# A change to a kernel

A Trainium2 kernel in raw Bass. Each change is traced through the code before it is run; then its result is given, and at the end why.

## The inputs

From the reference program:

~~~python
D_MODEL = 2048
BATCH = 1
SEQ = 256
DEPTH = 1
DEC_BATCH = 1
DEC_SEQ = 64
PAST_LEN = 128
CHUNK = 64
WINDOW = 128
WIN_CHUNKS = WINDOW // CHUNK
HEAD_DIM = 64
ATTN_WIDTH = D_MODEL // 2
N_Q_HEADS = ATTN_WIDTH // HEAD_DIM
N_KV_HEADS = N_Q_HEADS // 4
GQA_GROUP = N_Q_HEADS // N_KV_HEADS
KV_WIDTH = N_KV_HEADS * HEAD_DIM
POOL_WINDOWS = (2, 4, 8, 16)
N_POOL_GROUPS = len(POOL_WINDOWS)
POOL_WIDTH = D_MODEL - ATTN_WIDTH
POOL_GROUP_WIDTH = POOL_WIDTH // N_POOL_GROUPS
POOL_HIST = max(POOL_WINDOWS) - 1
D_FF = 4 * D_MODEL
PLE_DIM = 256
IN_WIDTH = ATTN_WIDTH + 2 * KV_WIDTH + POOL_WIDTH + 2 * D_MODEL
NORM_EPS = 1e-6
MASK_VALUE = -1e30
kernel_name = "chunk_causal_swa_sink_pool_hybrid_step"
_drawn_inputs = setup_inputs
def setup_inputs(seed: int = 0) -> dict:
    key = jax.random.key(seed)
    ks = jax.random.split(key, 24)
    nrm = lambda k, shape, s=1.0: (jax.random.normal(k, shape, jnp.float32) * s)
    gain = lambda k, shape: 1.0 + 0.1 * jax.random.normal(k, shape, jnp.float32)
    return {
        'x_prompt': nrm(ks[0], (BATCH, SEQ, D_MODEL)),
        'x_sample': nrm(ks[1], (DEC_BATCH, DEC_SEQ, D_MODEL)),
        'cache_k': nrm(ks[2], (DEPTH, DEC_BATCH, WINDOW, N_KV_HEADS, HEAD_DIM)),
        'cache_v': nrm(ks[3], (DEPTH, DEC_BATCH, WINDOW, N_KV_HEADS, HEAD_DIM)),
        'state_pool': nrm(ks[4], (DEPTH, DEC_BATCH, POOL_HIST, POOL_WIDTH)),
        'p_prompt': nrm(ks[5], (DEPTH, BATCH, SEQ, PLE_DIM)),
        'p_sample': nrm(ks[6], (DEPTH, DEC_BATCH, DEC_SEQ, PLE_DIM)),
        'g_mix': gain(ks[7], (DEPTH, D_MODEL)),
        'w_in': nrm(ks[8], (DEPTH, D_MODEL, IN_WIDTH), D_MODEL ** -0.5),
        'attn_sinks': nrm(ks[9], (DEPTH, N_Q_HEADS), 0.5),
        'w_branch_a': nrm(ks[10], (DEPTH, ATTN_WIDTH, D_MODEL), ATTN_WIDTH ** -0.5),
        'pool_group_w': nrm(ks[11], (DEPTH, N_POOL_GROUPS, POOL_GROUP_WIDTH, POOL_GROUP_WIDTH), POOL_GROUP_WIDTH ** -0.5),
        'pool_scale': gain(ks[12], (DEPTH, POOL_WIDTH)),
        'w_branch_b': nrm(ks[13], (DEPTH, POOL_WIDTH, D_MODEL), POOL_WIDTH ** -0.5),
        'w_out': nrm(ks[14], (DEPTH, D_MODEL, D_MODEL), D_MODEL ** -0.5),
        'g_mlp': gain(ks[15], (DEPTH, D_MODEL)),
        'w_up': nrm(ks[16], (DEPTH, D_MODEL, D_FF), D_MODEL ** -0.5),
        'w_down': nrm(ks[17], (DEPTH, D_FF, D_MODEL), D_FF ** -0.5),
        'g_ple': gain(ks[18], (DEPTH, D_MODEL)),
        'w_ple_gate': nrm(ks[19], (DEPTH, D_MODEL, D_MODEL), D_MODEL ** -0.5),
        'w_ple_proj': nrm(ks[20], (DEPTH, PLE_DIM, D_MODEL), PLE_DIM ** -0.5),
        'g_ple_post': gain(ks[21], (DEPTH, D_MODEL)),
        'g_final': gain(ks[22], (D_MODEL,)),
    }
def setup_inputs(seed=0):
    import zlib
    import numpy as np
    out = dict(_drawn_inputs(seed))
    spreads = {}
    factors = {'attn_sinks': 8.0, 'g_ple': 4.642}
    for name, (base, spread) in spreads.items():
        noise = np.random.default_rng([zlib.crc32(name.encode()), seed]).standard_normal(out[name].shape)
        drawn = base * np.exp(spread * noise) if base else spread * noise
        out[name] = __import__('jax').numpy.asarray(drawn.astype(out[name].dtype))
    for name, factor in factors.items():
        out[name] = (out[name] * factor).astype(out[name].dtype)
    return out
~~~

## The kernel

This version passes the check below. Parts that the changes do not touch are left out, as marked.

~~~python
from contextlib import ExitStack, contextmanager
import concourse.bass as bass
from concourse import mybir
ALU = mybir.AluOpType
ACT = mybir.ActivationFunctionType
AX = mybir.AxisListType
F32 = mybir.dt.float32
F32R = mybir.dt.float32r
P = 128
D = 2048
SEQ, DEC = 256, 64
T = DEC + SEQ
CHUNK = 64
HD = 64
NH, NKV = 16, 4
FF = 4 * D
PLE = 256
POOL_W = (16, 8, 4, 2)
HIST = max(POOL_W) - 1
EPS = 1e-6
MASK = -1e30
KD = D // P
KA = KD // 2
KP = PLE // P
NPAIR = NKV * HD // P
QPP = KA // NPAIR
FB = 4
KF = FF // P // FB
TILES = 16
UNIT = TILES * P
HALF = UNIT // 2
RAW = 4
SPLIT = 4
BANKS = 4
AHEAD = 2
SPLIT_AFTER = 4
U_FIRST = 0
U_KV = U_FIRST + 1
U_Q = U_KV + 2 * NPAIR
U_U = U_Q + KA
U_POOL = U_U + KA
U_MIX = U_POOL + 1
MIX = 6
U_OUT = U_MIX + KA * MIX
U_P0 = U_OUT + KD
U_MLP = U_P0 + 1
U_LAST = U_MLP + (FB - 1) * 2 * KF
U_GATE = U_LAST + 2 * KF
UNITS = U_GATE + KD
C_U = U_U - U_KV
C_POOL = C_U + KA
C_MIX = C_POOL + KA
C_OUT = C_MIX + KA * 8
C_P0 = C_OUT + KD
C_MLP = C_P0 + KD // 2
C_LAST = C_MLP + (FB - 1) * 2 * KF
C_GATE = C_LAST + 2 * KF
assert RAW == 4 and not any(c % BANKS for c in (C_U, C_POOL, C_MIX, C_OUT, C_P0, C_MLP, C_LAST, C_GATE))
STORED_FIRST = U_LAST - 1
def stored(u):
    return STORED_FIRST if u == U_FIRST else u - 1 if u < U_LAST else u
KX = 3 * CHUNK + SEQ
NB = T // CHUNK
KEYS = 2 * CHUNK
def window(b):
    return 0 if b == 0 else CHUNK * (b + 1)
PL = 2 * HIST + T
PL_S, PL_P = HIST, 2 * HIST + DEC
GROUPS = [(b, p) for p in range(NPAIR) for b in range(NB)]
NG = len(GROUPS)
STEPS = NG + 3
PAIR = QPP * CHUNK
assert PAIR == QPP // 2 * KEYS and NG % 2 == 0
U_STEP = U_Q + QPP
assert U_STEP + STEPS - 1 == U_POOL
DOUBLINGS = [POOL_W[c * P * len(POOL_W) // (KA * P)].bit_length() - 1 for c in range(KA)]
C_OWN = KA // 2
DOUBLED = [sum(DOUBLINGS[:c + 1]) for c in range(KA)]
@contextmanager
def fours(eng, first, end):
    with eng.Fori(0, (end - first) // 4, 1) as k:
        yield k * 4 + first
LAST_BLOCKS = (0, P, T - P)
LAST_NEW = (0, P, 2 * P)
NL = len(LAST_BLOCKS)
X_PARTS = 8
HALVED = 3
WARM = 8
FIRST_PIECES = (0, HALF // 2, HALF)
SUM_AT = 12
LAST = KD - 1
LAST_HALVES = ((0, T // 2), (T // 2, T))
Y_PARTS = ((0, T // 2), (T // 2, T), (T, 2 * T), *((c * T, (c + 2) * T) for c in range(2, KD, 2)))
def small_ready(eng, used, full, u, n, o):
    if o % 4 == 3:
        eng.wait_ge(used, 2 * u + o // 4 + 1)
    else:
        eng.wait_ge(full, 6 * n + 3 * (o // 4) + o % 4 + 1)
def encoder_step(nc, x, cache_k, cache_v, hist, p_in, weights, gains, post_scale, sinks, alibi,
                 inv_count, ident_in, y, kv_prompt, kv_sample, pool_out):
    ctx = ExitStack()
    with ctx:
        def sb(name, cols, dt=F32, on=ctx):
            return on.enter_context(nc.sbuf_tensor(name, [P, cols], dt))
        def psum(name):
            return ctx.enter_context(nc.psum_tensor(name, [P, 512], F32))
        def sem(name):
            return ctx.enter_context(nc.semaphore(name))
# ... lines 109 to 117 left out
        with ExitStack() as early:
# ... lines 119 to 122 left out
            prob_t = sb("prob_t", 2 * QPP * P, F32, early)
            odd_sum = prob_t[:, 0:T]
            mx, neg, rs, es, rec = (sb(n, NG * QPP, F32, early) for n in ("mx", "neg", "rs", "es", "rec"))
        xb_hi, xb_lo = sb("xb_hi", KD * T, F32R), sb("xb_lo", KD * T, F32R)
        with ExitStack() as first:
            p_first = sb("p_first", KP * T, F32, first)
            e_sq_first = sb("e_sq_first", T, F32, first)
        with ExitStack() as early:
            a_hi, a_lo = sb("a_hi", KA * T, F32R, early), sb("a_lo", KA * T, F32R, early)
            with ExitStack() as earlier:
                q = sb("q", KA * T, F32, earlier)
            b_hi, b_lo = sb("b_hi", KA * T, F32R, early), sb("b_lo", KA * T, F32R, early)
        e = sb("e", KD * T)
        p_raw = sb("p_raw", KP * T)
        p_hi, p_lo = sb("p_hi", KP * T, F32R), sb("p_lo", KP * T, F32R)
        e_sq = sb("e_sq", T)
        last_var, last_r = sb("last_var", NL), sb("last_r", NL)
        part_hi, part_lo, ones_r = sb("part_hi", T, F32R), sb("part_lo", T, F32R), sb("ones_r", P, F32R)
        sb("unused", 4 * KA * T - KD * T - 3 * KP * T - T - 2 * T - P - NL * 2)
        with ExitStack() as early:
            pline = sb("pline", 2 * PL, F32, early)
            pacc = sb("pacc", 2 * PL, F32, early)
            pfix = sb("pfix", HIST, F32, early)
            icnt = sb("icnt", len(POOL_W) * HIST, F32, early)
            hst = sb("hst", KA * HIST, F32, early)
            tail = sb("tail", KA * 2 * HIST, F32, early)
        sg = sb("sg", 4 * T)
        ple = sb("ple", T)
        re = sb("re", T)
        tv = sb("tv", 2 * T)
        sq = sb("sq", 2 * T)
        sumsq, esum = sb("sumsq", T), sb("esum", T)
        r = sb("r", T)
        ones, ident = sb("ones", P), sb("ident", P)
        g_all = sb("g_all", 5 * KD)
        G_MIX, G_MLP, G_PLE, G_POST, G_FIN = range(5)
        pscale = sb("pscale", KA)
        sink, sink_in = sb("sink", KA), sb("sink_in", 2 * KA)
        def gain(g, c):
            return g_all[:, bass.ds(g * KD + c, 1)]
        def tt(c):
            return bass.ds(c * T, T)
        def duo(t, parity):
            return t[:, parity * T:(parity + 1) * T]
        def x_square(c):
            return duo(tv if c & 2 else sq, c % 2)
        acc = [psum(f"acc{i}") for i in range(BANKS)]
        sm_ps = ctx.enter_context(nc.psum_tensor("sm_ps", [P, 2 * 512], F32))
# ... lines 171 to 174 left out
        spill = nc.dram_tensor("e_spill", (P, KA * T), F32, kind="Internal").ap()
        sums = (m_ps, s_ps)
        pool_spare = {4: s_ps, 5: m_ps}
        embed_spare = {4: t_ps, 5: o_ps, 6: m_ps}
# ... lines 179 to 186 left out
        x_in = [sem(f"x_in{i}") for i in range(X_PARTS)]
        p_in_first = [sem(f"p_in_first{k}") for k in range(KP)]
        warm, warmed = sem("warm"), sem("warmed")
        ev_dve, ev_act = sem("ev_dve"), sem("ev_act")
        spilled, e_back = sem("spilled"), sem("e_back")
        gains_in, const_in = sem("gains_in"), sem("const_in")
        kv_cache = sem("kv_cache")
        h_in = sem("h_in")
        p_loaded = sem("p_loaded")
        out_small = sem("out_small")
        y_out = sem("y_out")
        fill = sem("fill")
        xh, xl = sem("xh"), sem("xl")
        xs = sem("xs")
        xadd, xodd = sem("xadd"), sem("xodd")
        n_mm = sem("n_mm")
        n_var = sem("n_var")
        part_h, part_l = sem("part_h"), sem("part_l")
        n_first = sem("n_first")
        n_std = sem("n_std")
        n_r = sem("n_r")
        v_tr, v_copy = sem("v_tr"), sem("v_copy")
        sink_done = sem("sink_done")
        line_a = sem("line_a")
        line_s = sem("line_s")
        dbl = sem("dbl")
        p_d = sem("p_d")
        ph, pl = sem("ph"), sem("pl")
# ... lines 215 to 240 left out
        CONSTS = 16 * (8 + 4 * NPAIR)
        block = ctx.enter_context(nc.Block())
        @block.sync
        def _(sp):
            def load(u, stored_at, slot):
                nc.sync.dma_start(raw[:, slot * UNIT:(slot + 1) * UNIT],
                                  weights[bass.ds(stored_at * P, P), :]).then_inc(raw_in[slot], 16)
            def load_part(u, a, z, done):
                at = stored(u) * P
                nc.sync.dma_start(raw[:, u * UNIT + a:u * UNIT + z], weights[at:at + P, a:z]).then_inc(done, 16)
            def load_x(i):
                n = KD * T // X_PARTS
                nc.sync.dma_start(h[:, i * n:(i + 1) * n], x[:, i * n:(i + 1) * n]).then_inc(x_in[i], 16)
            for a, z, done in zip(FIRST_PIECES, (*FIRST_PIECES[1:], UNIT), (quarter_in, first_in[0], raw_in[0])):
                load_part(U_FIRST, a, z, done)
            load_x(0)
            load_x(1)
            load_part(1, 0, HALF, first_in[1])
            for i in range(2, 5):
                load_x(i)
            load_part(1, HALF, UNIT, raw_in[1])
            for i in range(5, X_PARTS):
                load_x(i)
            load_part(2, 0, HALF, first_in[2])
            load_part(2, HALF, UNIT, raw_in[2])
            for dst, src in ((pscale, post_scale), (icnt, inv_count), (ident, ident_in), (hst, hist)):
                nc.sync.dma_start(dst[:, :], src).then_inc(const_in, 16)
            load(3, stored(3), 3)
            for n in range(4 * NPAIR):
                p, side, odd = n // 4, n // 2 % 2, n % 2
                to, of = (slice(h * CHUNK, (h + 1) * CHUNK) for h in (odd, side))
                at, half = p * QPP, QPP // 2
                nc.sync.dma_start(
                    bias[to, (at + side * half) * KEYS:(at + (side + 1) * half) * KEYS].rearrange(
                        "t (c k) -> t c k", c=half),
                    alibi[of, at * KEYS:(at + QPP) * KEYS].rearrange(
                        "t (c o k) -> t c o k", c=half, o=2)[:, :, odd, :]).then_inc(const_in, 16)
            for n in range(4):
                side, odd = divmod(n, 2)
                to, of = (slice(h * CHUNK, (h + 1) * CHUNK) for h in (odd, side))
                nc.sync.dma_start(sink_in[to, side * KA:(side + 1) * KA], sinks[of, :]).then_inc(const_in, 16)
            sp.wait_ge(used, 2)
            load(RAW, stored(RAW), 0)
            for u in range(RAW + 1, 2 * RAW):
                sp.wait_ge(lo_done, 2 * (u - RAW))
                load(u, stored(u), u % RAW)
            sp.wait_ge(ev_dve, KA // 2)
            sp.wait_ge(ev_act, KA // 2)
            nc.sync.dma_start(spill, e_first[:, :]).then_inc(spilled, 16)
            tail_at = U_LAST - (U_LAST - RAW) % RAW
            with fours(sp, 2 * RAW, tail_at) as u:
                for s in range(RAW):
                    sp.wait_ge(lo_done, 2 * u + (2 * s - 2 * RAW))
                    load(u + s, u + (s - 1), s)
            for u in range(tail_at, U_LAST):
                sp.wait_ge(lo_done, 2 * (u - RAW))
                load(u, stored(u), u % RAW)
            with fours(sp, U_LAST, UNITS) as u:
                for s in range(RAW):
                    sp.wait_ge(lo_done, 2 * u + (2 * s - 2 * RAW))
                    load(u + s, u + s, (U_LAST + s) % RAW)
        @block.gpsimd
        def _(pool):
            nc.gpsimd.memset(odd_sum, 0.0).then_inc(xodd, 1)
            for n in range(KD // 2):
                pool.wait_ge(xs, 2 * n + 2)
                pool.wait_ge(xodd, n + 1)
                nc.gpsimd.tensor_tensor(odd_sum, odd_sum, x_square(2 * n + 1), ALU.add).then_inc(xodd, 1)
            pool.wait_ge(xodd, KD // 2 + 1)
            def embedding_square(n, src, square):
                if n:
                    pool.wait_ge(e_add, n)
                nc.gpsimd.tensor_tensor(square[:, :], src, src, ALU.mult).then_inc(e_s, 1)
                pool.wait_ge(e_s, n + 1)
                nc.gpsimd.tensor_tensor(esum[:, :], esum[:, :], square[:, :], ALU.add).then_inc(e_add, 1)
            pool.wait_ge(ml, 2)
            pool.wait_ge(taken, U_Q - U_KV)
            for c in range(KA):
                if c % 2:
                    pool.wait_ge(ev_act, c // 2 + 1)
                else:
                    pool.wait_ge(ev_dve, c // 2 + 1)
                embedding_square(c, e_first[:, tt(c)], e_sq_first)
            pool.wait_ge(const_in, CONSTS)
            for n in range(4):
                if n:
                    pool.wait_ge(sink_done, n)
                side, odd = divmod(n, 2)
                rows = slice(odd * CHUNK, (odd + 1) * CHUNK)
                nc.gpsimd.tensor_copy(
                    sink[rows, :].rearrange("t (p s c) -> t p s c", p=NPAIR, s=2)[:, :, side, :],
                    sink_in[rows, side * KA:(side + 1) * KA].rearrange("t (p c o) -> t p c o", p=NPAIR, o=2)[:, :, :, odd]
                ).then_inc(sink_done, 1)
            def probabilities(g):
                pool.wait_ge(at_r, g + 1)
                pg = prob[:, (g % 3) * QPP * KEYS:(g % 3 + 1) * QPP * KEYS].rearrange("p (c k) -> p c k", c=QPP)
                of = rec[:, g * QPP:(g + 1) * QPP].unsqueeze(2).broadcast_to([P, QPP, KEYS])
                nc.gpsimd.tensor_tensor(pg, pg, of, ALU.mult).then_inc(at_p, 1)
            pool.wait_ge(sink_done, 4)
            for g in range(U_U - U_STEP - 1):
                probabilities(g)
            n = 0
            for c in range(KA):
# ... lines 344 to 347 left out
                src = pline[:, (c % 2) * PL:(c % 2 + 1) * PL]
                pool.wait_ge(line_a, c + 1)
                pool.wait_ge(taken, C_U + c + 1)
                for k in range(DOUBLINGS[c]):
                    s = 1 << k
                    if k == 0 and c >= 2:
                        pool.wait_ge(p_d, 2 * c - 2)
                    if k == 1 and c:
                        pool.wait_ge(p_d, 2 * c)
                    dst = pacc[:, (n % 2) * PL:(n % 2 + 1) * PL]
                    if n:
                        pool.wait_ge(dbl, n)
                    nc.gpsimd.tensor_tensor(dst[:, 2 * s - 1:PL], src[:, 2 * s - 1:PL], src[:, s - 1:PL - s],
                                            ALU.add).then_inc(dbl, 1)
                    n += 1
                    src = dst
                    if k == min(2, DOUBLINGS[c]) - 1 and U_U - U_STEP - 1 + c < NG:
                        probabilities(U_U - U_STEP - 1 + c)
            for c in range(KA):
                pool.wait_ge(taken, C_P0 + c + 1)
                embedding_square(KA + c, e[:, tt(c)], e_sq)
        @block.tensor
        def _(pe):
            def unit(u, parity, chunk, bank, depth, x_hi, x_lo, moving=None, ready=None, inner=False, spare={}):
                for t in range(TILES):
# ... lines 373 to 389 left out
                    elif inner and k == depth - 1:
                        mm.then_inc(full, 1)
            def partition_sum(n, *sources):
                if n >= 2:
                    pe.wait_ge(n_var, n - 1)
                for i, src in enumerate(sources):
                    mm = nc.tensor.matmul(sums[n % 2][:, 0:T], ones[:, :], src,
                                          start=i == 0, stop=i == len(sources) - 1)
                mm.then_inc(n_mm, 1)
            def split_sum(n):
                pe.wait_ge(part_l, n)
                pe.wait_ge(n_var, n - 1)
                for i, part in enumerate((part_hi, part_lo)):
                    mm = nc.tensor.matmul(sums[n % 2][:, 0:T], ones_r[:, :], part[:, :], start=i == 0, stop=i == 1)
                mm.then_inc(n_mm, 1)
            def step(i):
                if 0 <= i - 2 < NG:
# ... lines 407 to 414 left out
                if i % 2 == 0 and i < NG:
# ... lines 416 to 419 left out
                    for g in (i, i + 1):
                        b, p = GROUPS[g]
                        if b == 0:
                            pe.wait_ge(taken, U_Q - U_KV + (p + 1) * QPP)
                        kc = p * KX + window(b)
                        for c in range(QPP // 2):
# ... lines 426 to 451 left out
            for t in range(TILES):
                o, k = divmod(t, KP)
                if t * P in FIRST_PIECES:
                    pe.wait_ge((quarter_in, first_in[0], raw_in[0])[FIRST_PIECES.index(t * P)], 16)
                if t < KP:
                    pe.wait_ge(p_in_first[k], 16)
                mm = nc.tensor.matmul(first_bank[o][:, 0:T], raw[:, t * P:(t + 1) * P], p_first[:, tt(k)],
                                      start=k == 0, stop=k == KP - 1)
                if t % 8 == 7:
                    mm.then_inc(used, 1)
                elif k == KP - 1:
                    mm.then_inc(full, 1)
            pe.wait_ge(ev_dve, 2)
            pe.wait_ge(ev_act, 2)
            for u in range(U_KV, U_STEP):
                unit(u, u % 2, u - U_KV, (u - U_KV) % BANKS, KD, xa_hi, xa_lo,
                     ready=(lambda o, k: pe.wait_ge(xl, k + 1)) if u == U_KV else None)
                if u == U_KV + 2:
                    pe.wait_ge(ev_act, KA // 2)
                    pe.wait_ge(xadd, KD // 2)
                    pe.wait_ge(xodd, KD // 2 + 1)
                    partition_sum(0, sumsq[:, :], odd_sum)
            pe.wait_ge(taken, U_Q - U_KV)
            pe.wait_ge(kv_cache, 32)
            pe.wait_ge(const_in, CONSTS)
            pe.wait_ge(ev_dve, KA // 2)
            for n in range(NB * NPAIR):
                b, p = divmod(n, NPAIR)
                at = p * KX + window(b)
                mm = nc.tensor.transpose((s_ps, t_ps, o_ps)[n // 4][:, (n % 4) * P:(n % 4 + 1) * P],
                                         vx[:, at:at + KEYS], ident[:, :])
                if n % 4 == 3 or n == NB * NPAIR - 1:
                    mm.then_inc(v_tr, 1)
            for u in range(U_STEP, U_POOL):
                unit(u, u % 2, u - U_KV, (u - U_KV) % BANKS, KD, xa_hi, xa_lo)
                step(u - U_STEP)
            unit(U_POOL, U_POOL % 2, C_POOL, 0, 2, d_hi, d_lo, moving=lambda o, k: o // 2 * 2 + k,
# ... lines 489 to 502 left out
            def embed(u, chunk):
                unit(u, u % 2, chunk, 0, KP, p_hi, p_lo, moving=lambda o, k: k,
                     ready=lambda o, k: pe.wait_ge(el, k + 1), inner=True, spare=embed_spare)
            embed(U_P0, C_P0)
            split_sum(1)
            def up_down(u0, c0, n, at, between=None):
                with fours(pe, 0, KF) as i:
                    for s in range(4):
                        unit(i + u0 + s, (at + s) % 2, i + c0 + s, s, KD, xa_hi, xa_lo,
                             ready=(lambda o, k: pe.wait_ge(fl, k + 1)) if s == 0 else None)
                if between:
                    between()
                with fours(pe, 0, KF) as i:
                    for s in range(4):
                        unit(i + u0 + (KF + s), (at + s) % 2, i + c0 + (KF + s), s, KF, xb_hi, xb_lo,
                             ready=(lambda o, k: pe.wait_ge(ul, n + (2 + k + 1))) if s == 0 else None)
            with pe.Fori(0, FB - 1, 1) as b:
                up_down(b * (2 * KF) + U_MLP, b * (2 * KF) + C_MLP, b * KF, U_MLP)
            def embedding_sum():
                split_sum(2)
            up_down(U_LAST, C_LAST, (FB - 1) * KF, U_LAST, embedding_sum)
            def gate(u, s, ready=None):
                unit(u + s, (U_GATE + s) % 2, u + (s + C_GATE - U_GATE), s, KD, xa_hi, xa_lo, ready=ready)
# ... lines 526 to 533 left out
            for i, at in enumerate(LAST_BLOCKS):
                mm = nc.tensor.matmul(m_ps[:, i:i + 1], sumsq[:, at:at + P], ones[:, 0:1], start=True, stop=True)
            mm.then_inc(n_mm, 1)
            for i in range(9):
                nc.tensor.matmul((o_ps, t_ps)[i % 2][:, :], w_hi[:, 0:P], xa_hi[:, 0:4 * P], start=True, stop=True)
            pe.wait_ge(last_sq, 2)
            for i, at in enumerate(LAST_BLOCKS):
                last = (KD - 1) % 2 * T + at
                mm = nc.tensor.matmul(t_ps[:, i:i + 1], sq[:, last:last + P], ones[:, 0:1], start=True, stop=True)
            mm.then_inc(n_mm, 1)
            for i in range(5):
                nc.tensor.matmul(o_ps[:, :], w_hi[:, 0:P], xa_hi[:, 0:4 * P], start=True, stop=True)
            pe.wait_ge(n_r, 4 * 5)
            for i, at in enumerate(LAST_BLOCKS):
                new = LAST_NEW[i]
                mm = nc.tensor.matmul(s_ps[:, new:at + P], last_r[:, i:i + 1].broadcast_to([P, P]),
                                      ident[:, new - at:P], start=True, stop=True)
            mm.then_inc(spread, 1)
        @block.scalar
        def _(act):
            def split(u, at, halves=range(2)):
                slot = at % RAW
                for half in halves:
                    in_halves = isinstance(u, int) and u < HALVED
                    if in_halves and half == 0:
# ... lines 559 to 567 left out
            def rounds(u, at):
                return 4 * u + (16 - 4 * (at % RAW))
            def ahead(u, at, halves=range(2)):
                split(u + AHEAD, at + AHEAD, halves)
            def part_high(n, of, done, count):
                act.wait_ge(done, count)
                if n > 1:
                    act.wait_ge(n_mm, n)
                nc.scalar.activation(part_hi[:, :], of[:, :], ACT.Copy).then_inc(part_h, 1)
            def root(n, var, out, cols=T):
                act.wait_ge(n_var, n + 1)
                nc.scalar.activation(out[:, 0:cols], var[:, 0:cols], ACT.Sqrt).then_inc(n_std, 1)
            for k in range(KP):
                nc.scalar.dma_start(p_first[:, tt(k)], p_in[:, tt(k)]).then_inc(p_in_first[k], 16)
# ... lines 582 to 584 left out
            def evict_first(c):
                small_ready(act, used, full, U_FIRST, 0, c)
                nc.scalar.activation(e_first[:, tt(c)], first_bank[c][:, 0:T], ACT.Copy).then_inc(ev_act, 1)
            def high(c):
                if c % 2 == 0:
                    act.wait_ge(x_in[c // 2], 16)
                nc.scalar.activation(xa_hi[:, tt(c)], h[:, tt(c)], ACT.Copy, scale=gain(G_MIX, c)).then_inc(xh, 1)
# ... lines 592 to 605 left out
            for c in range(KD):
                if c >= 4:
                    act.wait_ge(*((xodd, c // 2) if c % 2 else (xadd, c // 2 - 1)))
                nc.scalar.activation(x_square(c), h[:, tt(c)], ACT.Square).then_inc(xs, 1)
                if c == SPLIT_AFTER:
                    ahead(U_KV, U_KV)
            ahead(U_KV + 1, U_KV + 1)
            act.wait_ge(xl, KD)
            act.wait_ge(xs, KD)
            for line, cache in ((kx, cache_k), (vx, cache_v)):
                nc.scalar.dma_start(line.rearrange("p (n k) -> p n k", n=NPAIR)[:, :, 0:CHUNK],
                                    cache.rearrange("(n p) k -> p n k", p=P)).then_inc(kv_cache, 16)
            root(0, sumsq, r)
            for u in range(U_KV + 2, U_STEP):
                ahead(u, u)
            act.wait_ge(e_add, KA)
            act.wait_ge(taken, U_Q - U_KV)
            act.wait_ge(kv_cache, 32)
            for n, line in enumerate((kx, vx)):
                lv = line.rearrange("p (n k) -> p n k", n=NPAIR)
                for dst, cols in ((kv_sample, lv[:, :, 0:KEYS]), (kv_prompt, lv[:, :, KX - KEYS:KX])):
                    nc.scalar.dma_start(dst[n].rearrange("(n p) k -> p n k", p=P), cols).then_inc(out_small, 16)
            for n, bank in enumerate((s_ps, t_ps, o_ps)):
                act.wait_ge(v_tr, n + 1)
                m = min(4, NB * NPAIR - 4 * n) * P
# ... lines 631 to 647 left out
            def exponents(i):
                if i < NG:
                    act.wait_ge(at_m, i + 1)
                    for c in range(QPP):
                        at = ((i % 3) * QPP + c) * KEYS
                        n = i * QPP + c
                        nc.scalar.activation(prob[:, at:at + KEYS], prob[:, at:at + KEYS], ACT.Exp,
                                             bias=neg[:, n:n + 1], accum_out=rs[:, n:n + 1])
                    mine = slice(i * QPP, (i + 1) * QPP)
                    nc.scalar.activation(es[:, mine], es[:, mine], ACT.Exp).then_inc(at_e, 1)
            act.wait_ge(spilled, 16)
            def pool_high(c):
                act.wait_ge(p_d, 2 * c + 2)
                nc.scalar.activation(d_hi[:, tt(c)], duo(tv, c % 2), ACT.Copy).then_inc(ph, 1)
            def history(c):
                line = pline[:, (c % 2) * PL:(c % 2 + 1) * PL]
                if c >= 2:
                    act.wait_ge(p_d, 2 * (c - 1))
                nc.scalar.activation(line[:, 0:HIST], hst[:, c * HIST:(c + 1) * HIST], ACT.Copy).then_inc(line_a, 1)
# ... lines 667 to 721 left out
            def finish(n, c, g, high, parity):
                square(n, parity)
                nc.scalar.activation(high[:, tt(c)], duo(tv, parity), ACT.Copy, scale=gain(g, c)).then_inc(fh, 1)
                nc.scalar.activation(h[:, tt(c)], duo(tv, parity), ACT.Copy).then_inc(hc, 1)
            def square(n, parity):
                act.wait_ge(fa, n + 1)
                nc.scalar.activation(duo(sq, parity), duo(tv, parity), ACT.Square).then_inc(fs, 1)
            def out_chunks(first, end):
                with fours(act, first, end) as i:
                    for s in range(4):
                        ahead(i + (U_OUT + s), U_OUT + s)
                        act.wait_ge(taken, i + (C_OUT + s + 1))
                        finish(i + s, i + s, G_MLP, xa_hi, s % 2)
# ... lines 735 to 742 left out
            def up(u0, c0, n, at, first=0, end=KF):
                with fours(act, first, end) as i:
                    for s in range(4):
                        ahead(i + u0 + s, at + s)
                        act.wait_ge(taken, i + c0 + (s + 1))
                        act.wait_ge(ul, i + n + (s + 1))
                        nc.scalar.activation(duo(sq, s % 2), duo(tv, s % 2), ACT.Square)
                        nc.scalar.activation(xb_hi[:, bass.ds((i + s) * T, T)], duo(tv, s % 2),
                                             ACT.Square).then_inc(uh, 1)
# ... lines 752 to 760 left out
            def last_down(first, end):
                with fours(act, first, end) as i:
                    for s in range(4):
                        ahead(i + (U_LAST + KF + s), U_LAST + KF + s)
                        act.wait_ge(taken, i + (C_LAST + KF + s + 1))
                        finish(i + (KD + s), i + s, G_PLE, xa_hi, s % 2)
# ... lines 767 to 772 left out
            def gate(n, parity):
                act.wait_ge(taken, n + (C_GATE + 1))
                nc.scalar.activation(duo(tv, parity), duo(tv, parity), ACT.Sigmoid).then_inc(gs, 1)
                act.wait_ge(gv, 3 * n + 3)
                square(n + 2 * KD, parity)
                nc.scalar.activation(h[:, tt(n)], duo(tv, parity), ACT.Copy, scale=gain(G_FIN, n)).then_inc(hc, 1)
# ... lines 779 to 797 left out
            nc.scalar.activation(h[:, tt(LAST)], duo(tv, odd), ACT.Copy, scale=gain(G_FIN, LAST)).then_inc(hc, 1)
            root(4, last_var, last_r, NL)
            for i, (a, z) in enumerate(Y_PARTS):
                act.wait_ge(yv, i + 1)
# ... lines 802 to 804 left out
        def _(dve):
            def split(u, at, halves=range(2)):
                for half in halves:
                    dve.wait_ge(hi_done, 2 * u + (half - 1))
                    dst = (2 * (at % 2) + half) * HALF
                    src = (at % RAW) * UNIT + half * HALF
                    nc.vector.tensor_tensor(w_lo[:, dst:dst + HALF], raw[:, src:src + HALF],
                                            w_hi[:, dst:dst + HALF], ALU.subtract).then_inc(lo_done, 1)
            def ahead(u, at, halves=range(2)):
                split(u + AHEAD, at + AHEAD, halves)
            def factor(n, var, out, cols=T):
                inverse_root(n, var, out, cols)
                newton(n, var, out, cols)
            def inverse_root(n, var, out, cols=T):
                dve.wait_ge(n_mm, n + 1)
                mean = nc.vector.tensor_scalar(var[:, 0:cols], sums[n % 2][:, 0:cols], 1.0 / D, EPS, ALU.mult, ALU.add)
                if n == 4:
                    mean.then_inc(n_first, 1)
                    dve.wait_ge(n_first, 1)
                    dve.wait_ge(n_mm, n + 2)
                    mean = nc.vector.scalar_tensor_tensor(out=var[:, 0:cols], in0=t_ps[:, 0:cols], scalar=1.0 / D,
                                                          in1=var[:, 0:cols], op0=ALU.mult, op1=ALU.add)
                mean.then_inc(n_var, 1)
                dve.wait_ge(n_std, n + 1)
                nc.vector.reciprocal(out[:, 0:cols], out[:, 0:cols]).then_inc(n_r, 1)
            def newton(n, var, out, cols=T):
                v, f = var[:, 0:cols], out[:, 0:cols]
                dve.wait_ge(n_r, 4 * n + 1)
                nc.vector.tensor_tensor(v, v, f, ALU.mult).then_inc(n_r, 1)
                dve.wait_ge(n_r, 4 * n + 2)
                nc.vector.scalar_tensor_tensor(out=v, in0=v, scalar=-0.5, in1=f,
                                               op0=ALU.mult, op1=ALU.mult).then_inc(n_r, 1)
                dve.wait_ge(n_r, 4 * n + 3)
                nc.vector.scalar_tensor_tensor(out=f, in0=v, scalar=1.5, in1=f,
                                               op0=ALU.add, op1=ALU.mult).then_inc(n_r, 1)
                dve.wait_ge(n_r, 4 * n + 4)
            def part_low(n, of):
                dve.wait_ge(part_h, n)
                nc.vector.tensor_tensor(part_lo[:, :], of[:, :], part_hi[:, :], ALU.subtract).then_inc(part_l, 1)
            def clear_sum(n):
                nc.vector.memset(sumsq[:, :], 0.0).then_inc(zero, 1)
                dve.wait_ge(zero, n + 1)
            nc.vector.memset(w_lo[:, 3 * HALF:3 * HALF + 512].bitcast(F32), 0.0).then_inc(warm, 1)
            nc.vector.memset(ones[:, :], 1.0).then_inc(hc, 2)
            dve.wait_ge(hc, 2)
            nc.vector.memset(sumsq[:, :], 0.0).then_inc(fill, 1)
            nc.vector.memset(esum[:, :], 0.0).then_inc(ml, 2)
            dve.wait_ge(ml, 2)
# ... lines 853 to 857 left out
            def evict_first(c):
                small_ready(dve, used, full, U_FIRST, 0, c)
                nc.vector.tensor_copy(e_first[:, tt(c)], first_bank[c][:, 0:T]).then_inc(ev_dve, 1)
            def low(c):
                dve.wait_ge(xh, c + 1)
                nc.vector.scalar_tensor_tensor(out=xa_lo[:, tt(c)], in0=h[:, tt(c)], scalar=gain(G_MIX, c),
                                               in1=xa_hi[:, tt(c)], op0=ALU.mult, op1=ALU.subtract).then_inc(xl, 1)
# ... lines 865 to 874 left out
            for c in range(10, KD):
                low(c)
            split(2, 2)
            evict_first(4)
            evict_first(6)
            for c in range(0, KD, 2):
                dve.wait_ge(xs, c + 1)
                if c:
                    dve.wait_ge(xadd, c // 2)
                nc.vector.tensor_tensor(sumsq[:, :], sumsq[:, :], x_square(c), ALU.add).then_inc(xadd, 1)
                if c == SPLIT_AFTER:
                    ahead(U_KV, U_KV)
            ahead(U_KV + 1, U_KV + 1)
            for line in (kx, vx):
                nc.vector.memset(line.rearrange("p (n k) -> p n k", n=NPAIR)[:, :, 2 * CHUNK:3 * CHUNK], 0.0)
            inverse_root(0, sumsq, r)
            newton(0, sumsq, r)
            ahead(U_KV + 2, U_KV + 2, [0])
            for n, line in enumerate((kx, vx)):
                for p in range(NPAIR):
                    u = n * NPAIR + p
                    dve.wait_ge(used, 2 * (U_KV + u) + 2)
                    at = p * KX
                    nc.vector.tensor_tensor(line[:, at + CHUNK:at + 2 * CHUNK], acc[u][:, 0:DEC], r[:, 0:DEC], ALU.mult)
                    nc.vector.tensor_tensor(line[:, at + 3 * CHUNK:at + KX], acc[u][:, DEC:T], r[:, DEC:T],
                                            ALU.mult).then_inc(taken, 1)
                    if u == 0:
                        ahead(U_KV + 2, U_KV + 2, [1])
                    if u == 3:
                        ahead(U_KV + 3, U_KV + 3)
            clear_sum(0)
            small = [0]
            def link(ins):
                small[0] += 1
                ins.then_inc(at_c, 1)
                dve.wait_ge(at_c, small[0])
            def denominators(g):
                if 0 <= g < NG:
                    mine = slice(g * QPP, (g + 1) * QPP)
                    dve.wait_ge(at_e, g + 1)
                    link(nc.vector.tensor_tensor(rs[:, mine], rs[:, mine], es[:, mine], ALU.add))
                    nc.vector.reciprocal(rec[:, mine], rs[:, mine]).then_inc(at_r, 1)
            def queries(u):
                dve.wait_ge(used, 2 * u + 2)
                two, odd = divmod(u - U_Q, 2)
                nc.vector.tensor_tensor(
                    q[:, two * 2 * T:(two + 1) * 2 * T].rearrange("p (b o t) -> p b o t", b=NB, o=2)[:, :, odd, :],
                    acc[(u - U_KV) % BANKS][:, 0:T].rearrange("p (b t) -> p b t", b=NB),
                    r[:, :].rearrange("p (b t) -> p b t", b=NB), ALU.mult).then_inc(taken, 1)
                ahead(u, u, [0])
                denominators(u - U_STEP - 1)
                ahead(u, u, [1])
            for u in range(U_Q, U_STEP):
                queries(u)
            def step(i):
# ... lines 930 to 938 left out
                if i < NG:
# ... lines 940 to 946 left out
                    nc.vector.scalar_tensor_tensor(
# ... lines 948 to 950 left out
                        in1=bias[:, p * QPP * KEYS:(p + 1) * QPP * KEYS].rearrange("p (s k) -> p s k", s=2),
                        op0=ALU.mult, op1=ALU.add).then_inc(at_s, 1)
                    dve.wait_ge(at_s, i + 1)
                    if b == 1:
# ... lines 955 to 958 left out
                    nc.vector.tensor_tensor(es[:, mine], sink[:, p * QPP:(p + 1) * QPP], neg[:, mine],
                                            ALU.add).then_inc(at_m, 1)
            def pool_mean(c):
                w = POOL_W[c // 2]
# ... lines 963 to 979 left out
            def doublings(c):
# ... lines 981 to 983 left out
                for k in range(DOUBLINGS[c]):
# ... lines 985 to 989 left out
                    nc.vector.tensor_tensor(dst[:, 2 * s - 1:PL], src[:, 2 * s - 1:PL], src[:, s - 1:PL - s],
                                            ALU.add).then_inc(dbl, 1)
                    src = dst
            def pool_low(c):
                dve.wait_ge(ph, c + 1)
                nc.vector.tensor_tensor(d_lo[:, tt(c)], duo(tv, c % 2), d_hi[:, tt(c)], ALU.subtract).then_inc(pl, 1)
# ... lines 996 to 1037 left out
            with dve.Fori(0, KA // 2, 1) as jj:
                for g in range(2):
# ... lines 1040 to 1052 left out
                    for s in range(2):
# ... lines 1054 to 1059 left out
                        nc.vector.tensor_tensor(xb_hi[:, m], sg[:, tt(s)], sg[:, tt(2 + s)], ALU.add)
                        nc.vector.tensor_tensor(sg[:, tt(s)], sg[:, tt(s)], sg[:, tt(2 + s)], ALU.add).then_inc(mv, 1)
                        dve.wait_ge(mv, j * 2 + (s + 1))
                        nc.vector.tensor_tensor(xb_lo[:, m], sg[:, tt(s)], xb_hi[:, m], ALU.subtract).then_inc(ml, 1)
                    ahead(u + 5, at + 5)
            def residual(c, bank, out):
                nc.vector.tensor_tensor(out, h[:, tt(c)], acc[bank][:, 0:T], ALU.add).then_inc(taken, 1)
            def finish(n, c, g, high, low, parity):
                dve.wait_ge(fh, n + 1)
                nc.vector.scalar_tensor_tensor(out=low[:, tt(c)], in0=duo(tv, parity), scalar=gain(g, c),
                                               in1=high[:, tt(c)], op0=ALU.mult, op1=ALU.subtract).then_inc(fl, 1)
                add_square(n, parity)
            def add_square(n, parity):
                dve.wait_ge(fs, n + 1)
                dve.wait_ge(fa, n + 2)
                nc.vector.tensor_tensor(sumsq[:, :], sumsq[:, :], duo(sq, parity), ALU.add).then_inc(fa, 1)
            nc.vector.memset(ones_r[:, :].bitcast(F32), 1.0)
            dve.wait_ge(h_in, 16)
            def out_chunks(first, end):
                with fours(dve, first, end) as i:
                    for s in range(4):
                        c = i + s
                        dve.wait_ge(used, 2 * i + (2 * (U_OUT + s) + 2))
                        dve.wait_ge(hc, c + 1)
                        residual(c, s, duo(tv, s % 2))
                        ahead(i + (U_OUT + s), U_OUT + s)
                        finish(c, c, G_MLP, xa_hi, xa_lo, s % 2)
# ... lines 1087 to 1091 left out
            def embed(u, n):
                for o in range(KD // 2):
                    if o == 2:
                        part_low(1, sumsq)
                    small_ready(dve, used, full, u, 2 + n, o)
                    of = embed_spare.get(o, acc[o % BANKS])
                    nc.vector.tensor_copy(e[:, tt(n * (KD // 2) + o)], of[:, 0:T]).then_inc(taken, 1)
                    if o >= KD // 2 - 2:
                        ahead(u, u, [o - (KD // 2 - 2)])
# ... lines 1101 to 1103 left out
            def up(u0, c0, n, at, first=0, end=KF):
                with fours(dve, first, end) as i:
                    for s in range(4):
                        dve.wait_ge(used, 2 * i + 2 * u0 + (2 * s + 2))
                        nc.vector.scalar_tensor_tensor(out=duo(tv, s % 2), in0=acc[s][:, 0:T], scalar=0.0,
                                                       in1=r[:, :], op0=ALU.max, op1=ALU.mult).then_inc(taken, 1)
                        ahead(i + u0 + s, at + s)
                        dve.wait_ge(uh, i + n + (s + 1))
                        m = bass.ds((i + s) * T, T)
                        nc.vector.tensor_tensor(xb_lo[:, m], duo(sq, s % 2), xb_hi[:, m], ALU.subtract).then_inc(ul, 1)
# ... lines 1114 to 1124 left out
            def last_down(first, end):
                with fours(dve, first, end) as i:
                    for s in range(4):
                        dve.wait_ge(used, 2 * i + (2 * (U_LAST + KF + s) + 2))
                        dve.wait_ge(hc, i + (KD + s + 1))
                        residual(i + s, s, duo(tv, s % 2))
                        ahead(i + (U_LAST + KF + s), U_LAST + KF + s)
                        finish(i + (KD + s), i + s, G_PLE, xa_hi, xa_lo, s % 2)
# ... lines 1133 to 1141 left out
            def ple_chunk(n, bank, between=None):
# ... lines 1143 to 1153 left out
                dve.wait_ge(gv, 3 * n + 2)
                nc.vector.tensor_tensor(duo(tv, parity), h[:, tt(n)], ple[:, :], ALU.add).then_inc(gv, 1)
                add_square(n + 2 * KD, parity)
            dve.wait_ge(e_back, 16)
# ... lines 1158 to 1177 left out
            for i, (a, z) in enumerate(LAST_HALVES):
                dve.wait_ge(gv, 3 * LAST + i + 2)
                nc.vector.tensor_tensor(tv[:, odd * T + a:odd * T + z], h[:, LAST * T + a:LAST * T + z], ple[:, a:z],
                                        ALU.add).then_inc(last_sum, 1)
            for i, (a, z) in enumerate(LAST_HALVES):
                dve.wait_ge(last_sum, i + 1)
# ... lines 1184 to 1196 left out
def _tiles(w, np):
    i, o = w.shape
    return w.reshape(i // P, P, o // P, P).transpose(2, 1, 0, 3)
def _units(w, np):
    t = _tiles(w, np)
    per = TILES // t.shape[2]
    n = t.shape[0] // per
    return t.reshape(n, per, P, t.shape[2], P).transpose(0, 2, 1, 3, 4).reshape(n, P, UNIT)
def kernel(**inputs):
# ... lines 1206 to 1234 left out
    def feature_major(s, p):
        t = np.concatenate([s, p]).T
        return np.ascontiguousarray(t.reshape(-1, P, T).transpose(1, 0, 2)).reshape(P, -1)
    def cols(v):
        return v.reshape(-1, P).T
# ... lines 1240 to 1247 left out
    def cached(c):
        return c[0, 0].reshape(KEYS, NKV * HD)[CHUNK:].T
# ... lines 1250 to 1264 left out
    for name, v in arrays.items():
        v = np.ascontiguousarray(v)
        sent[f"in_{name}"] = v
        args[name] = nc.dram_tensor(f"in_{name}", v.shape, mybir.dt.from_np(v.dtype), kind="ExternalInput").ap()
    for name, shape in outs.items():
        args[name] = nc.dram_tensor(f"out_{name}", shape, F32, kind="ExternalOutput").ap()
# ... lines 1271 to 1273 left out
    def rows(v):
        return v.T.reshape(1, 1, KEYS, NKV, HD)
# ... lines 1276 to 1282 left out
~~~

## The check

Each version is built for the chip and then run in the instruction-level simulator with its race detector on. The run must end, and the outputs must be finite and agree with the reference within bounds. A version can fail by a data race, a semaphore race, a deadlock, NaN or inf, wrong values, a read of memory that it has not written, or a refusal by the build. The simulator fills memory that was never written with NaN and refuses most reads of bytes that still belong to an earlier tile.

## Change 1, to the kernel above

~~~diff
--- before.py
+++ after.py
@@ -199,6 +199,7 @@
         xh, xl = sem("xh"), sem("xl")
         xs = sem("xs")
         xadd, xodd = sem("xadd"), sem("xodd")
+        xall, half_set, root_first = sem("xall"), sem("half_set"), sem("root_first")
         n_mm = sem("n_mm")
         n_var = sem("n_var")
         part_h, part_l = sem("part_h"), sem("part_l")
@@ -302,11 +303,15 @@
         @block.gpsimd
         def _(pool):
             nc.gpsimd.memset(odd_sum, 0.0).then_inc(xodd, 1)
+            nc.gpsimd.memset(re[:, :], -0.5).then_inc(half_set, 1)
             for n in range(KD // 2):
                 pool.wait_ge(xs, 2 * n + 2)
                 pool.wait_ge(xodd, n + 1)
                 nc.gpsimd.tensor_tensor(odd_sum, odd_sum, x_square(2 * n + 1), ALU.add).then_inc(xodd, 1)
             pool.wait_ge(xodd, KD // 2 + 1)
+            pool.wait_ge(half_set, 1)
+            pool.wait_ge(n_var, 1)
+            nc.gpsimd.tensor_tensor(r[:, :], sumsq[:, :], re[:, :], ALU.pow).then_inc(root_first, 1)
             def embedding_square(n, src, square):
                 if n:
                     pool.wait_ge(e_add, n)
@@ -468,9 +473,8 @@
                      ready=(lambda o, k: pe.wait_ge(xl, k + 1)) if u == U_KV else None)
                 if u == U_KV + 2:
                     pe.wait_ge(ev_act, KA // 2)
-                    pe.wait_ge(xadd, KD // 2)
-                    pe.wait_ge(xodd, KD // 2 + 1)
-                    partition_sum(0, sumsq[:, :], odd_sum)
+                    pe.wait_ge(xall, 1)
+                    partition_sum(0, sumsq[:, :])
             pe.wait_ge(taken, U_Q - U_KV)
             pe.wait_ge(kv_cache, 32)
             pe.wait_ge(const_in, CONSTS)
@@ -543,7 +547,7 @@
             mm.then_inc(n_mm, 1)
             for i in range(5):
                 nc.tensor.matmul(o_ps[:, :], w_hi[:, 0:P], xa_hi[:, 0:4 * P], start=True, stop=True)
-            pe.wait_ge(n_r, 4 * 5)
+            pe.wait_ge(n_r, 4 * 4)
             for i, at in enumerate(LAST_BLOCKS):
                 new = LAST_NEW[i]
                 mm = nc.tensor.matmul(s_ps[:, new:at + P], last_r[:, i:i + 1].broadcast_to([P, P]),
@@ -615,7 +619,6 @@
             for line, cache in ((kx, cache_k), (vx, cache_v)):
                 nc.scalar.dma_start(line.rearrange("p (n k) -> p n k", n=NPAIR)[:, :, 0:CHUNK],
                                     cache.rearrange("(n p) k -> p n k", p=P)).then_inc(kv_cache, 16)
-            root(0, sumsq, r)
             for u in range(U_KV + 2, U_STEP):
                 ahead(u, u)
             act.wait_ge(e_add, KA)
@@ -825,19 +828,19 @@
                     mean = nc.vector.scalar_tensor_tensor(out=var[:, 0:cols], in0=t_ps[:, 0:cols], scalar=1.0 / D,
                                                           in1=var[:, 0:cols], op0=ALU.mult, op1=ALU.add)
                 mean.then_inc(n_var, 1)
-                dve.wait_ge(n_std, n + 1)
+                dve.wait_ge(n_std, n)
                 nc.vector.reciprocal(out[:, 0:cols], out[:, 0:cols]).then_inc(n_r, 1)
             def newton(n, var, out, cols=T):
                 v, f = var[:, 0:cols], out[:, 0:cols]
-                dve.wait_ge(n_r, 4 * n + 1)
+                dve.wait_ge(n_r, 4 * n - 3)
                 nc.vector.tensor_tensor(v, v, f, ALU.mult).then_inc(n_r, 1)
-                dve.wait_ge(n_r, 4 * n + 2)
+                dve.wait_ge(n_r, 4 * n - 2)
                 nc.vector.scalar_tensor_tensor(out=v, in0=v, scalar=-0.5, in1=f,
                                                op0=ALU.mult, op1=ALU.mult).then_inc(n_r, 1)
-                dve.wait_ge(n_r, 4 * n + 3)
+                dve.wait_ge(n_r, 4 * n - 1)
                 nc.vector.scalar_tensor_tensor(out=f, in0=v, scalar=1.5, in1=f,
                                                op0=ALU.add, op1=ALU.mult).then_inc(n_r, 1)
-                dve.wait_ge(n_r, 4 * n + 4)
+                dve.wait_ge(n_r, 4 * n)
             def part_low(n, of):
                 dve.wait_ge(part_h, n)
                 nc.vector.tensor_tensor(part_lo[:, :], of[:, :], part_hi[:, :], ALU.subtract).then_inc(part_l, 1)
@@ -884,16 +887,21 @@
                 nc.vector.tensor_tensor(sumsq[:, :], sumsq[:, :], x_square(c), ALU.add).then_inc(xadd, 1)
                 if c == SPLIT_AFTER:
                     ahead(U_KV, U_KV)
-            ahead(U_KV + 1, U_KV + 1)
+            ahead(U_KV + 1, U_KV + 1, [0])
+            dve.wait_ge(xadd, KD // 2)
+            dve.wait_ge(xodd, KD // 2 + 1)
+            nc.vector.tensor_tensor(sumsq[:, :], sumsq[:, :], odd_sum, ALU.add).then_inc(xall, 1)
             for line in (kx, vx):
                 nc.vector.memset(line.rearrange("p (n k) -> p n k", n=NPAIR)[:, :, 2 * CHUNK:3 * CHUNK], 0.0)
-            inverse_root(0, sumsq, r)
-            newton(0, sumsq, r)
+            ahead(U_KV + 1, U_KV + 1, [1])
+            dve.wait_ge(n_mm, 1)
+            nc.vector.tensor_scalar(sumsq[:, :], sums[0][:, 0:T], 1.0 / D, EPS, ALU.mult, ALU.add).then_inc(n_var, 1)
             ahead(U_KV + 2, U_KV + 2, [0])
             for n, line in enumerate((kx, vx)):
                 for p in range(NPAIR):
                     u = n * NPAIR + p
                     dve.wait_ge(used, 2 * (U_KV + u) + 2)
+                    dve.wait_ge(root_first, 1)
                     at = p * KX
                     nc.vector.tensor_tensor(line[:, at + CHUNK:at + 2 * CHUNK], acc[u][:, 0:DEC], r[:, 0:DEC], ALU.mult)
                     nc.vector.tensor_tensor(line[:, at + 3 * CHUNK:at + KX], acc[u][:, DEC:T], r[:, DEC:T],
~~~

### Trace

1. The hunks, in order.
 - Three new semaphores: `xall`, `half_set`, `root_first`.
 - GpSimd: a memset of `re` to -0.5, and later `r = sumsq ** re`.
 - PE: the first partition sum takes `sumsq` alone, behind `xall`.
 - PE: the last `n_r` wait goes from 20 to 16.
 - ACT: `root(0, sumsq, r)` is removed.
 - DVE helpers: waits on `n_std` and `n_r` are shifted by one use.
 - DVE: `ahead(U_KV + 1, ...)` is cut into halves, `odd_sum` is folded into `sumsq`, and the mean is written directly with `n_var`. `root_first` is waited on before `r` is used.

2. Do the shifted counts close? `root` is now printed only for later uses, with `root(4, last_var, last_r, NL)` last. Use 1 raises `n_std` to 1 and `dve.wait_ge(n_std, n)` asks for 1; use 4 asks for 4. For `n_r`, use 1 produces 1 to 4 and the waits are 4n-3 = 1, then 2, 3, 4. Use 4 produces 13 to 16, which meets the PE's `4 * 4`. `n_var` still gets its first increment, from the new `tensor_scalar`, so `root(1)` asking for 2 is unchanged. Calls of uses 1 to 3 are in left-out lines, but the numbering they need is kept.

3. Is the fold ordered? `xadd` is raised once for each even `c`, so 8 = `KD // 2`. `xodd` is raised by the memset and 8 additions, so 9 = `KD // 2 + 1`. DVE waits for both before `sumsq += odd_sum`. Its own previous write to `sumsq` is therefore complete, which matters because the Trainium skill says the drain does not make a same-engine read-after-write safe. The PE waits for `xall`, so the two waits it lost are implied.

4. Does `odd_sum`, a view of `prob_t`, still outlive its reader? The last reader is now the DVE add. Its completion leads by `xall` to the PE, by `n_mm` back to DVE, and then by `n_var` to Pool. Later attention work follows DVE's `taken` increments. The early region is not reused ahead of that chain.

5. Could the new order deadlock? Unit numbers: `U_KV` = 1, and `ahead(U_KV)` splits unit 3 while `ahead(U_KV + 1)` splits unit 4. The PE issues the sum after unit 3. DVE splits unit 3 inside the loop at `c == 4`. The first half of unit 4 needs `hi_done` 7; by double buffering this waits at most on unit 2, which precedes the sum and needs no `xall`. The ACT lines deciding that reuse are left out, and the split itself existed before. After `xall`, the second half of unit 4 again depends only on unit 2. Then `n_mm` 1 depends on unit 3 and `xall`, both already reachable. The half split of unit 5 comes after that.

6. Pool side: it finishes `xodd`, then waits `n_var` 1. Nothing on the path to `n_var` needs Pool after `xodd` 9. ACT's squares need `xodd` only up to 7. DVE waits `root_first` for `taken`, and Pool's next `taken` wait comes after its `pow`. So no cycle forms there.

7. What did ACT's removed root order? It held `n_var` 1, a read of `sumsq` and a write of `r`. ACT now runs on into the later `ahead` calls, whose own waits sit in the partly left-out `split`. The visible later ACT work waits for `e_add` 8 and `taken` 4, which come after `root_first`. No printed ACT line relied on `n_var` alone.

8. `r` and `sumsq`: Pool reads `sumsq` after `n_var` 1, which is attached to the completing DVE instruction. `clear_sum(0)` overwrites `sumsq` only after the loop whose every trip has `dve.wait_ge(root_first, 1)`. The write of `r` comes before the first multiplication for the same reason, and `queries` follows on DVE. Rewriting `r` in `root(1)` needs `n_var` 2, which DVE raises much later.

9. Operand rules: `pow` has three fp32 SBUF operands of 320 columns; GpSimd touches no PSUM. The Trainium skill does not say which ALU operations GpSimd's two-tensor form accepts, so this remains a risk at the build. The base is mean square plus 1e-6, hence positive, so -0.5 gives a finite reciprocal root. Dropping Newton leaves the root as accurate as `pow` itself. The mean reads one PSUM tensor on DVE, which is legal.

10. Which bytes are `re`? The `early` stack with `pline`, `pacc`, `pfix`, `icnt`, `hst`, `tail` is closed before `sg`, so the later tensors can start on its bytes. In columns: `pline` 0-700, `pacc` to 1400, `pfix` to 1415, `icnt` to 1475, `hst` to 1595, `tail` to 1835. Then `sg` takes 0-1280, `ple` to 1600, `re` 1600-1920. So `re` shares bytes with `tail`, and `hst` stops 5 columns (20 bytes) short of it.

11. Is `tail` touched before `pow` reads `re`? Its writers are in left-out lines; it is sized as two histories per pool chunk, so it is expected to be filled from pool units, whose evictions follow `root_first`. Is `hst` hit? Its DMA is unordered with the memset, so an overlap would be a race. Packed exactly, none exists. If each tensor were rounded up to 32 bytes, `hst` would end at byte 6432 and `re` would start at 6400, and the last 8 columns would collide. The printed code does not show such rounding for raw tensors, so this stays open as the main risk.

12. `half_set` orders memset before `pow`, and each new semaphore has one producer. Later writes to `re` in the embedding part come after DVE has passed `root_first`.

13. Weighing: no certain fault is found; counts, cycles and value lifetimes close. The riskiest new access is the early memset of `re` beside `hst`, closed if the `sb(...)` lines from `pline` to `hst` pack exactly; a collision would show first as a data race. Next is the legality of `pow`. For the arithmetic chain, `dve.wait_ge(root_first, 1)` is the closing line. The forecast is a pass, with the layout as the chief doubt.

Verdict before the run: it passes the check (chance of passing: 69 in 100).

### Result

The version failed with a data race.

~~~text
RaceCondition: Single-core race (core 0)
WRITE(hst) without proper synchronization with prior op WRITE(re) which is Pool instruction #6, but this WRITE is only synchronized with Pool instructions through #4. The current op is SDMA packets on HWDGE queue of SP (qSPDynamicHW) engines 0,1,2,3,4,5,6,7,8,9,10,11,12,13,14,15 (#18 on engine 0).
Prior Instruction I-222 :  PL Memset out=[dt.float32@re_set:[[320, 128], [1, 320]]] mode=Const constant=3204448256  update:S[half_set]++1
Current Instruction I-70 :  SP DMACopy out=[dt.float32@hst_set:[[120, 128], [1, 120]]] in=[dt.float32@in_hist_set:[[120, 128], [1, 120]]] queue=qSPDynamicHW mode=Copy oob_is_err=True cce_op=AluOpType.bypass single_packet=False ant_dge_precooked=True  update:S[const_in]+=16
~~~

## Trying a fix

Step 11 found this: with 32-byte rounding, `hst` ends at byte 6432 and `re` starts at 6400. SP's `hst` load and Pool's `half_set` memset are unordered. Waiting would still corrupt `hst`, so the exponent needs free bytes: `e_sq_first`, first used after `taken` 4.

~~~diff
--- before.py
+++ after.py
@@ -304,5 +304,5 @@
         def _(pool):
             nc.gpsimd.memset(odd_sum, 0.0).then_inc(xodd, 1)
-            nc.gpsimd.memset(re[:, :], -0.5).then_inc(half_set, 1)
+            nc.gpsimd.memset(e_sq_first[:, :], -0.5).then_inc(half_set, 1)
             for n in range(KD // 2):
                 pool.wait_ge(xs, 2 * n + 2)
@@ -312,5 +312,5 @@
             pool.wait_ge(half_set, 1)
             pool.wait_ge(n_var, 1)
-            nc.gpsimd.tensor_tensor(r[:, :], sumsq[:, :], re[:, :], ALU.pow).then_inc(root_first, 1)
+            nc.gpsimd.tensor_tensor(r[:, :], sumsq[:, :], e_sq_first[:, :], ALU.pow).then_inc(root_first, 1)
             def embedding_square(n, src, square):
                 if n:
~~~

`e_sq_first` has the needed 320 columns, and no space is added. Its first square waits for `taken` 4, which DVE raises only after `root_first`, so the exponent's read is complete before the overwrite. It is allocated beside `p_first`, and `a_hi` takes its bytes only for attention results. The remaining risks are an early use of those bytes in a left-out line and a fault in the `pow` path that the race hid. A pass is likely. Chance of passing: 84 in 100.

The patched version passed the check.

The run confirms that moving the constant off `re` removes the reported race and that `pow` on Pool builds; the patched version was not run on a chip. The patch cures the fault and gives up nothing. "Waiting would still corrupt `hst`" holds for a memset after the load; an `hst` load moved behind the weight loads that `root_first` needs, and held until `root_first`, would spare both. Held where it stands, it would keep SP from ever issuing `load(3, stored(3), 3)`. That `a_hi` takes the bytes "only for attention results" is a guess at left-out lines.

## Why change 1 failed

Two writes to shared bytes need an ordering, as the race message requires, and the earlier value must also be read before the later write lands. Before the change no printed Pool line wrote to `re` this early, so the unwaited load had the bytes to itself. A chip would likely be harmed: a late memset spoils history columns, and a load landing between the memset and the `pow` spoils exponents (not run).

The trace in hindsight. Step 11 reached the pair but did not settle it: it set "Packed exactly, none exists" against the rounded layout, though exact packing was equally unshown.

The printed code gave enough to weigh the other way. The change writes `re` at the very start, and the `hst` load has no wait before it. `pline` and `pacc` take 2800 bytes each, `pfix` 60 and `icnt` 240, none a multiple of 32. Rounding those four adds 52 bytes, against a gap of 20.

Step 13 then named this access the riskiest and still forecast a pass. Step 9's doubt about `pow` on Pool is closed by the patched version, which keeps it and passes.

To carry over. When a change gives an idle buffer an early write, list every tensor that shares its bytes, with any access to them that is not ordered with the new write, such as an unwaited DMA, and count a gap of a few bytes as an overlap unless the allocator's alignment is known.
